# Earlier placement of the q/k Square activations on ScalarE, among the v copies and the z-projection weight splits, in the GDN projection block

A Trainium2 kernel in raw Bass, reviewed for correctness before it was run.

## The reference

~~~python
import jax, jax.numpy as jnp
from jax import lax
import numpy as np
D_MODEL = 1024
BATCH = 1
SEQ = 512
DEPTH = 2
N_A_LAYERS = DEPTH // 2
N_B_LAYERS = DEPTH - N_A_LAYERS
GDN_HEADS = 8
GDN_DK = 128
GDN_DV = 128
D_QK = GDN_HEADS * GDN_DK
D_VA = GDN_HEADS * GDN_DV
GDN_CONV_CH = 2 * D_QK + D_VA
GDN_IN = 2 * D_QK + 2 * D_VA + 2 * GDN_HEADS
CONV_WIDTH = 4
CHUNK = 64
MLA_HEADS = 8
Q_LORA = 512
KV_LORA = 256
D_NOPE = 128
D_ROPE = 64
D_V = 128
ROPE_THETA = 10000.0
Q_BLOCK = 128
N_EXPERTS = 64
TOP_K = 8
N_GROUPS = 8
TOPK_GROUPS = 4
D_EXPERT = 256
D_SHARED = 256
ROUTED_SCALE = 2.5
EXPERT_BLOCK = 128
DN_ALPHA = (2 * DEPTH) ** 0.25
DN_BETA = (8 * DEPTH) ** -0.25
EPS = 1e-6
LN_EPS = 1e-5
F32 = jnp.float32
kernel_name = 'yoco_gdn_mla_moe_deepnorm'
def layer_norm(x, g, b):
    xf = x.astype(F32)
    mu = jnp.mean(xf, -1, keepdims=True)
    var = jnp.mean(jnp.square(xf - mu), -1, keepdims=True)
    return ((xf - mu) * lax.rsqrt(var + LN_EPS) * g + b).astype(x.dtype)
def rms_norm(x, w):
    xf = x.astype(F32)
    return (xf * lax.rsqrt(jnp.mean(xf * xf, -1, keepdims=True) + EPS) * w).astype(x.dtype)
def l2_norm(x):
    return x * lax.rsqrt(jnp.sum(x * x, -1, keepdims=True) + EPS)
def rope_tables(L):
    inv = 1.0 / (ROPE_THETA ** (jnp.arange(0, D_ROPE, 2, dtype=F32) / D_ROPE))
    ang = jnp.arange(L, dtype=F32)[:, None] * inv[None, :]
    return jnp.cos(ang), jnp.sin(ang)
def apply_rope(x, cos, sin):
    x1, x2 = jnp.split(x.astype(F32), 2, axis=-1)
    return jnp.concatenate([x1 * cos - x2 * sin, x2 * cos + x1 * sin], -1).astype(x.dtype)
def causal_dwconv_silu(x, w):
    C = x.shape[-1]
    y = lax.conv_general_dilated(x, w[:, None, :].astype(x.dtype), window_strides=(1,),
                                 padding=[(CONV_WIDTH - 1, 0)],
                                 dimension_numbers=('NWC', 'WIO', 'NWC'),
                                 feature_group_count=C)
    return jax.nn.silu(y)
def chunk_gated_delta_rule(q, k, v, g, beta):
    B, L, H, DK = q.shape
    DV = v.shape[-1]
    N = L // CHUNK
    def chunks(t):
        t = t.reshape((B, N, CHUNK, H) + t.shape[3:])
        return jnp.moveaxis(t, (1, 3), (0, 2))
    q, k, v, g, beta = (chunks(t) for t in (q, k, v, g, beta))
    g = jnp.cumsum(g, axis=-1)
    pos = jnp.arange(CHUNK)
    incl = pos[:, None] >= pos[None, :]
    strict = pos[:, None] > pos[None, :]
    decay = jnp.exp(jnp.where(incl, g[..., :, None] - g[..., None, :], -jnp.inf))
    kb = k * beta[..., None]
    lower = jnp.where(strict, jnp.einsum('nbhid,nbhjd->nbhij', kb, k) * decay, 0.0)
    rhs = jnp.concatenate([v * beta[..., None], kb * jnp.exp(g)[..., None]], -1)
    sol = lax.linalg.triangular_solve(jnp.eye(CHUNK, dtype=F32) + lower, rhs,
                                      left_side=True, lower=True, unit_diagonal=True)
    u, w = sol[..., :DV], sol[..., DV:]
    attn = jnp.einsum('nbhid,nbhjd->nbhij', q, k) * decay
    def step(S, inp):
        qc, kc, uc, wc, gc, ac = inp
        v_new = uc - jnp.einsum('bhck,bhkv->bhcv', wc, S)
        o = (jnp.einsum('bhck,bhkv->bhcv', qc * jnp.exp(gc)[..., None], S)
             + jnp.einsum('bhij,bhjv->bhiv', ac, v_new))
        g_last = gc[..., -1:]
        S = (S * jnp.exp(g_last)[..., None]
             + jnp.einsum('bhck,bhcv->bhkv', kc * jnp.exp(g_last - gc)[..., None], v_new))
        return S, o
    S0 = jnp.zeros((B, H, DK, DV), F32)
    _, o = lax.scan(step, S0, (q, k, u, w, g, attn))
    return jnp.moveaxis(o, (0, 2), (1, 3)).reshape(B, L, H, DV)
def gated_deltanet(x, w_in, conv_w, A_log, dt_bias, onorm_w, w_out):
    B, L, _ = x.shape
    H = GDN_HEADS
    proj = x @ w_in
    qkv, z, a, b = jnp.split(proj, [GDN_CONV_CH, GDN_CONV_CH + D_VA, GDN_CONV_CH + D_VA + H], axis=-1)
    qkv = causal_dwconv_silu(qkv, conv_w)
    q, k, v = jnp.split(qkv, [D_QK, 2 * D_QK], axis=-1)
    q = l2_norm(q.reshape(B, L, H, GDN_DK).astype(F32)) * (GDN_DK ** -0.5)
    k = l2_norm(k.reshape(B, L, H, GDN_DK).astype(F32))
    v = v.reshape(B, L, H, GDN_DV).astype(F32)
    beta = jax.nn.sigmoid(b.astype(F32))
    g = -jnp.exp(A_log.astype(F32)) * jax.nn.softplus(a.astype(F32) + dt_bias.astype(F32))
    o = chunk_gated_delta_rule(q, k, v, g, beta)
    o = rms_norm(o, onorm_w) * jax.nn.silu(z.reshape(B, L, H, GDN_DV).astype(F32))
    return o.reshape(B, L, D_VA).astype(x.dtype) @ w_out
def shared_mla_kv(h, w_dkv, kv_norm_w, w_ukv, cos, sin):
    B, L, _ = h.shape
    ckv = h @ w_dkv
    c = rms_norm(ckv[..., :KV_LORA], kv_norm_w)
    k_rope = apply_rope(ckv[..., KV_LORA:], cos, sin)
    kv = (c @ w_ukv).reshape(B, L, MLA_HEADS, D_NOPE + D_V)
    return kv[..., :D_NOPE], k_rope, kv[..., D_NOPE:]
def mla_attention(x, w_dq, qnorm_w, w_uq, w_o, k_nope, k_rope, v, cos, sin):
    B, L, _ = x.shape
    q = (rms_norm(x @ w_dq, qnorm_w) @ w_uq).reshape(B, L, MLA_HEADS, D_NOPE + D_ROPE)
    q_nope = q[..., :D_NOPE]
    q_rope = apply_rope(q[..., D_NOPE:], cos[:, None], sin[:, None])
    nb = L // Q_BLOCK
    scale = (D_NOPE + D_ROPE) ** -0.5
    kpos = jnp.arange(L)
    def blocks(t):
        return jnp.moveaxis(t.reshape((B, nb, Q_BLOCK) + t.shape[2:]), 1, 0)
    def attend(args):
        qn, qr, i = args
        s = (jnp.einsum('bqhd,bkhd->bhqk', qn, k_nope)
             + jnp.einsum('bqhd,bkd->bhqk', qr, k_rope)).astype(F32) * scale
        qpos = i * Q_BLOCK + jnp.arange(Q_BLOCK)
        s = jnp.where(kpos[None, :] <= qpos[:, None], s, -jnp.inf)
        p = jax.nn.softmax(s, axis=-1).astype(v.dtype)
        return jnp.einsum('bhqk,bkhd->bqhd', p, v)
    o = lax.map(attend, (blocks(q_nope), blocks(q_rope), jnp.arange(nb)))
    return jnp.moveaxis(o, 0, 1).reshape(B, L, MLA_HEADS * D_V) @ w_o
def swiglu(x, wg, wu, wd):
    return (jax.nn.silu(x @ wg) * (x @ wu)) @ wd
def route(xf, w_router, bias):
    T = xf.shape[0]
    scores = jax.nn.sigmoid((xf @ w_router).astype(F32))
    biased = scores + bias.astype(F32)
    grouped = biased.reshape(T, N_GROUPS, N_EXPERTS // N_GROUPS)
    group_score = lax.top_k(grouped, 2)[0].sum(-1)
    _, top_groups = lax.top_k(group_score, TOPK_GROUPS)
    group_mask = jax.nn.one_hot(top_groups, N_GROUPS, dtype=F32).sum(1) > 0
    expert_mask = jnp.repeat(group_mask, N_EXPERTS // N_GROUPS, axis=-1)
    _, idx = lax.top_k(jnp.where(expert_mask, biased, -jnp.inf), TOP_K)
    w = jnp.take_along_axis(scores, idx, axis=-1)
    w = w / (w.sum(-1, keepdims=True) + 1e-20) * ROUTED_SCALE
    return idx, w
def routed_experts(xf, idx, w, w_gate, w_up, w_down):
    T, D = xf.shape
    A = T * TOP_K
    n_blocks = -(-A // EXPERT_BLOCK) + N_EXPERTS
    flat_e = idx.reshape(A)
    order = jnp.argsort(flat_e)
    e_sorted = flat_e[order]
    counts = jnp.bincount(flat_e, length=N_EXPERTS)
    padded = (counts + EXPERT_BLOCK - 1) // EXPERT_BLOCK * EXPERT_BLOCK
    pad_end = jnp.cumsum(padded)
    pad_start = pad_end - padded
    start = jnp.cumsum(counts) - counts
    dest = pad_start[e_sorted] + jnp.arange(A) - start[e_sorted]
    slot_tok = jnp.full((n_blocks * EXPERT_BLOCK,), T, jnp.int32).at[dest].set((order // TOP_K).astype(jnp.int32))
    slot_w = jnp.zeros((n_blocks * EXPERT_BLOCK,), F32).at[dest].set(w.reshape(A)[order])
    block_e = jnp.minimum(jnp.searchsorted(pad_end, jnp.arange(n_blocks) * EXPERT_BLOCK, side='right'),
                          N_EXPERTS - 1)
    x_pad = jnp.concatenate([xf, jnp.zeros((1, D), xf.dtype)], axis=0)
    def step(acc, inp):
        tok, wt, e = inp
        y = swiglu(x_pad[tok], w_gate[e], w_up[e], w_down[e]).astype(F32) * wt[:, None]
        return acc.at[tok].add(y), None
    acc, _ = lax.scan(step, jnp.zeros((T + 1, D), F32),
                      (slot_tok.reshape(n_blocks, EXPERT_BLOCK), slot_w.reshape(n_blocks, EXPERT_BLOCK), block_e))
    return acc[:T]
def moe_ffn(x, w_router, router_bias, w_gate, w_up, w_down, ws_gate, ws_up, ws_down):
    B, L, D = x.shape
    xf = x.reshape(B * L, D)
    idx, w = route(xf, w_router, router_bias)
    y = routed_experts(xf, idx, w, w_gate, w_up, w_down) + swiglu(xf, ws_gate, ws_up, ws_down).astype(F32)
    return y.astype(x.dtype).reshape(B, L, D)
def setup_inputs(seed: int = 0) -> dict:
    key = jax.random.key(seed)
    keys = iter(jax.random.split(key, 40))
    D = D_MODEL
    NA, NB = N_A_LAYERS, N_B_LAYERS
    def nrm(shape, scale):
        return jax.random.normal(next(keys), shape, F32) * scale
    def gain(shape):
        return 1.0 + nrm(shape, 0.02)
    a_col_scale = jnp.concatenate([jnp.ones((2 * D_QK,), F32), jnp.full((D_VA,), DN_BETA, F32),
                                   jnp.ones((D_VA + 2 * GDN_HEADS,), F32)])
    dt = jnp.exp(jax.random.uniform(next(keys), (NA, GDN_HEADS), F32,
                                    minval=float(np.log(1e-3)), maxval=float(np.log(1e-1))))
    ukv_col_scale = jnp.tile(jnp.concatenate([jnp.ones((D_NOPE,), F32), jnp.full((D_V,), DN_BETA, F32)]), MLA_HEADS)
    return {
        'x': jax.random.normal(next(keys), (BATCH, SEQ, D), F32),
        'a_w_in': nrm((NA, D, GDN_IN), D ** -0.5) * a_col_scale,
        'a_conv_w': nrm((NA, CONV_WIDTH, GDN_CONV_CH), CONV_WIDTH ** -0.5),
        'a_A_log': jnp.log(jax.random.uniform(next(keys), (NA, GDN_HEADS), F32, minval=1.0, maxval=16.0)),
        'a_dt_bias': dt + jnp.log(-jnp.expm1(-dt)),
        'a_onorm_w': gain((NA, GDN_DV)),
        'a_w_out': nrm((NA, D_VA, D), D_VA ** -0.5 * DN_BETA),
        'b_w_dq': nrm((NB, D, Q_LORA), D ** -0.5),
        'b_qnorm_w': gain((NB, Q_LORA)),
        'b_w_uq': nrm((NB, Q_LORA, MLA_HEADS * (D_NOPE + D_ROPE)), Q_LORA ** -0.5),
        'b_w_o': nrm((NB, MLA_HEADS * D_V, D), (MLA_HEADS * D_V) ** -0.5 * DN_BETA),
        'kv_w_dkv': nrm((D, KV_LORA + D_ROPE), D ** -0.5),
        'kv_norm_w': gain((KV_LORA,)),
        'kv_w_ukv': nrm((KV_LORA, MLA_HEADS * (D_NOPE + D_V)), KV_LORA ** -0.5) * ukv_col_scale,
        'ln1_g': gain((DEPTH, D)),
        'ln1_b': nrm((DEPTH, D), 0.02),
        'ln2_g': gain((DEPTH, D)),
        'ln2_b': nrm((DEPTH, D), 0.02),
        'moe_w_router': nrm((DEPTH, D, N_EXPERTS), D ** -0.5),
        'moe_router_bias': nrm((DEPTH, N_EXPERTS), 0.01),
        'moe_w_gate': nrm((DEPTH, N_EXPERTS, D, D_EXPERT), D ** -0.5),
        'moe_w_up': nrm((DEPTH, N_EXPERTS, D, D_EXPERT), D ** -0.5),
        'moe_w_down': nrm((DEPTH, N_EXPERTS, D_EXPERT, D), D_EXPERT ** -0.5 * DN_BETA),
        'moe_ws_gate': nrm((DEPTH, D, D_SHARED), D ** -0.5),
        'moe_ws_up': nrm((DEPTH, D, D_SHARED), D ** -0.5),
        'moe_ws_down': nrm((DEPTH, D_SHARED, D), D_SHARED ** -0.5 * DN_BETA),
    }
def reference(x, a_w_in, a_conv_w, a_A_log, a_dt_bias, a_onorm_w, a_w_out,
              b_w_dq, b_qnorm_w, b_w_uq, b_w_o, kv_w_dkv, kv_norm_w, kv_w_ukv,
              ln1_g, ln1_b, ln2_g, ln2_b, moe_w_router, moe_router_bias,
              moe_w_gate, moe_w_up, moe_w_down, moe_ws_gate, moe_ws_up, moe_ws_down):
    L = x.shape[1]
    cos, sin = rope_tables(L)
    h = x
    k_nope = k_rope = v = None
    for layer in range(DEPTH):
        if layer < N_A_LAYERS:
            i = layer
            mix = gated_deltanet(h, a_w_in[i], a_conv_w[i], a_A_log[i], a_dt_bias[i], a_onorm_w[i], a_w_out[i])
        else:
            i = layer - N_A_LAYERS
            mix = mla_attention(h, b_w_dq[i], b_qnorm_w[i], b_w_uq[i], b_w_o[i], k_nope, k_rope, v, cos, sin)
        h = layer_norm(DN_ALPHA * h + mix, ln1_g[layer], ln1_b[layer])
        ffn = moe_ffn(h, moe_w_router[layer], moe_router_bias[layer], moe_w_gate[layer], moe_w_up[layer],
                      moe_w_down[layer], moe_ws_gate[layer], moe_ws_up[layer], moe_ws_down[layer])
        h = layer_norm(DN_ALPHA * h + ffn, ln2_g[layer], ln2_b[layer])
        if layer == N_A_LAYERS - 1:
            k_nope, k_rope, v = shared_mla_kv(h, kv_w_dkv, kv_norm_w, kv_w_ukv, cos, sin)
    return h
_drawn_inputs = setup_inputs
def setup_inputs(seed=0):
    import zlib
    import numpy as np
    out = dict(_drawn_inputs(seed))
    spreads = {}
    factors = {'b_qnorm_w': 8.0, 'kv_norm_w': 8.0}
    for name, (base, spread) in spreads.items():
        noise = np.random.default_rng([zlib.crc32(name.encode()), seed]).standard_normal(out[name].shape)
        drawn = base * np.exp(spread * noise) if base else spread * noise
        out[name] = __import__('jax').numpy.asarray(drawn.astype(out[name].dtype))
    for name, factor in factors.items():
        out[name] = (out[name] * factor).astype(out[name].dtype)
    return out
~~~

## The kernel before

This version passed the check below.

Parts that the change does not touch are left out, as marked.

~~~python
from contextlib import ExitStack
import numpy as np
import concourse.bass as bass
from concourse import mybir
F32 = mybir.dt.float32
F32R = mybir.dt.float32r
U32 = mybir.dt.uint32
I32 = mybir.dt.int32
ALU = mybir.AluOpType
ACT = mybir.ActivationFunctionType
AX = mybir.AxisListType
P = 128
T = 512
TT = T // P
D = 1024
KD = D // P
H = 8
HG = 4
CHUNK = 128
CHUNKS = P // CHUNK
CONV = 4
N_QKV = 3 * H
Q_LORA = 512
KQ = Q_LORA // P
KV_LORA = 256
KC = KV_LORA // P
D_ROPE = 64
RH = D_ROPE // 2
QH = P + D_ROPE
E = 64
GROUPS = 8
PER = E // GROUPS
TOP_GROUPS = 4
FE = 256
RING = 6
SLOTS_IN_RING = 12
EXPERT_SLOTS = ((0, 1, 2), (6, 7, 8), (3, 4, 5), (9, 10, 11))
UNIT = 2048
HALF = UNIT // 2
LOADED = 32
CAP = P
ROWS_MOVED = (64, 80, P)
SLOTS = CAP // 2
CH_GU = 4
CH = 1024
ROUTED_SCALE = 2.5
ALPHA = 4 ** 0.25
EPS = 1e-6
LN_EPS = 1e-5
NEG = -3.0e38
LEVELS = 7
ATT_SCALE = QH ** -0.5
(C_ID, C_CUM, C_INCL, C_AFTER, C_ONES, C_CAUSAL, C_TOK, C_LOW, C_M0, C_MT) = range(10)
N_CONST = C_MT + LEVELS
# ... lines 55 to 80 left out
def build(nc, a, out):
    ctx = ExitStack()
    with ctx:
        def sb(name, shape, dt=F32, scope=ctx):
            return scope.enter_context(nc.sbuf_tensor(name, shape, dt))
        def sem(name):
            return Count(ctx.enter_context(nc.semaphore(name)))
        def sb_both(name, shape, scope=ctx):
            with nc.sbuf_tensor(name + "_r", shape, F32R) as as_f32r:
                pass
            return sb(name, shape, scope=scope), as_f32r
        bank = [ctx.enter_context(nc.psum_tensor(f"bank{i}", [P, 512], F32)) for i in range(8)]
        h_rows = nc.dram_tensor("h_rows", (T, D + E), F32).ap()
        moe_sum = nc.dram_tensor("moe_sum", (T, D), F32).ap()
        gain_row = nc.dram_tensor("gain_row", (2, TT, H, P), F32).ap()
# ... lines 96 to 162 left out
        UNIT_OUT, UNIT_ROUTER, UNIT_SHARED, UNIT_EXPERT = [0, 0], [0, 0], [0, 0], [0, 0]
# ... lines 164 to 189 left out
        UNIT_DKV = len(units)
        DKV = (KV_LORA + D_ROPE) // 2
        for j in range(2):
            add_unit(rows_pk(a["kv_w_dkv"], DKV * j, DKV), DKV, ckv_ready, TT, next_slot())
        UNIT_DQ = len(units)
        for j in range(2):
            add_unit(rows_pk(a["b_w_dq"][0], 256 * j, 256), 256, cq_ready, TT * (j + 1), next_slot())
        UNIT_UKV = len(units)
        for j in range(2):
            add_unit(rows_kp(a["kv_w_ukv"], 1024 * j, 1024), 1024, ukv_ready, 8 * (j + 1), next_slot())
        UNIT_UQ = len(units)
# ... lines 201 to 252 left out
                n = 2 * tt + half
                act.wait_ge(tr_ready.sem, tr_ready.base + n + 1)
                nc.scalar.copy(hT[:, half * 4:half * 4 + 4, tt * P:(tt + 1) * P], heads(bank[n % 2][:, :])).then_inc(tr_copied.sem, 1)
        y_rows = ring[:, 6:8, :].rearrange("p a (b d) -> p (a b) d", d=D)
        def pe_rows(pe, tt):
            pe.wait_ge(ln_done.sem, ln_done.base + tt + 1)
            for half in range(2):
                n = 2 * tt + half
                if n >= 2:
                    pe.wait_ge(hT_copied.sem, hT_copied.base + n - 1)
                for j in range(4):
                    last = nc.tensor.transpose(bank[6 + half][:, j * P:(j + 1) * P], resid_block(tt, 4 * half + j), ident)
                last.then_inc(hT_ready.sem, 1)
        def act_rows(act, tt):
            for half in range(2):
                n = 2 * tt + half
                act.wait_ge(hT_ready.sem, hT_ready.base + n + 1)
                nc.scalar.copy(hT[:, half * 4:half * 4 + 4, tt * P:(tt + 1) * P], heads(bank[6 + half][:, :])).then_inc(hT_copied.sem, 1)
        def act_store_rows(act, tt):
            link(act, "act", nc.scalar.copy(y_rows[:, tt, :].rearrange("p (k q) -> p k q", k=KD), resid[:, tt, :].rearrange("p (q k) -> p k q", k=KD)))
            act.dma_start(h_rows[tt * P:(tt + 1) * P, 0:D], y_rows[:, tt, :]).then_inc(rows_stored.sem, 16)
        def pe_router(pe, layer, tt):
            if tt == 0:
                unit_wait(pe, UNIT_ROUTER[layer])
            w = unit_flat(UNIT_ROUTER[layer], KD * E).rearrange("p (k e) -> p k e", e=E)
            for k in range(KD):
                if k % 4 == 0:
                    pe.wait_ge(hT_copied.sem, hT_copied.base + 2 * tt + k // 4 + 1)
                last = nc.tensor.matmul(bank[2][:, tt * E:(tt + 1) * E], lhsT=hT[:, k, tt * P:(tt + 1) * P], rhs=w[:, k, :], start=k == 0, stop=k == KD - 1)
            if tt == TT - 1:
                last.then_inc(router_ready.sem, 1)
        def resid_block(tt, k):
            return resid[:, tt, :].rearrange("p (q k) -> p k q", k=KD)[:, k, :]
        ln_done = sem("ln_done")
        shift_done = sem("shift_done")
        trT_copied = sem("trT_copied")
        var_ready = sem("var_ready")
        std_ready = sem("std_ready")
        def dve_layer_norm(v, tt, stats, gain, bias):
            s = stats[:, tt, :]
            for half in range(2):
                last = nc.vector.bn_stats(s[:, 6 * half:6 * half + 6], resid[:, tt, half * 512:(half + 1) * 512])
            link(v, "dve", last)
            nc.vector.bn_aggr(s[:, 12:14], s[:, 0:12]).then_inc(var_ready.sem, 1)
            v.wait_ge(std_ready.sem, std_ready.base + tt + 1)
            link(v, "dve", nc.vector.reciprocal(s[:, 14:15], s[:, 14:15]))
            r = resid[:, tt, :]
            link(v, "dve", nc.vector.scalar_tensor_tensor(out=r, in0=r, scalar=s[:, 12:13], in1=gain[:, :], op0=ALU.subtract, op1=ALU.mult))
            nc.vector.scalar_tensor_tensor(out=r, in0=r, scalar=s[:, 14:15], in1=bias[:, :], op0=ALU.mult, op1=ALU.add).then_inc(ln_done.sem, 1)
        def act_layer_norm(act, tt, stats):
            act.wait_ge(var_ready.sem, var_ready.base + tt + 1)
            nc.scalar.activation(stats[:, tt, 14:15], stats[:, tt, 13:14], ACT.Sqrt, bias=eps_col[:, 1:2]).then_inc(std_ready.sem, 1)
        gdn = ExitStack()
        qkT, qkT_r = sb_both("qkT", [P, 2 * H, T], scope=gdn)
        v_tok = sb("v_tok", [P, TT, H, P], scope=gdn)
        z_gate = ring[:, 6:8, :].rearrange("p a (b d) -> p (a b) d", d=D)
        g_tok = sb("g_tok", [P, TT, H], scope=gdn)
        beta = sb("beta", [P, TT, H], scope=gdn)
        k_gain = sb("k_gain", [P, TT, H], scope=gdn)
        k_norm = sb("k_norm", [P, TT, H], scope=gdn)
        q_gain = sb("q_gain", [P, TT, H], scope=gdn)
        q_gain2 = sb("q_gain2", [P, TT, H], scope=gdn)
        o_rms = sb("o_rms", [P, TT, H], scope=gdn)
        onorm = sb("onorm", [P, 1], scope=gdn)
        proj = ExitStack()
        w_ab = sb("w_ab", [P, KD, 2 * H], scope=proj)
        conv_rows = sb("conv_rows", [CONV * N_QKV, P], scope=proj)
        conv_w = sb("conv_w", [P, CONV, N_QKV], scope=proj)
        a_log = sb("a_log", [P, H], scope=proj)
        dt_bias = sb("dt_bias", [P, H], scope=proj)
        conv_out = sb("conv_out", [P, 2, T], scope=proj)
        conv_act = sb("conv_act", [P, 2, T], scope=proj)
        squares = conv_out
        hT_h = sb("hT_h", [P, KD, T], F32R, scope=proj)
        hT_l = sb("hT_l", [P, KD, T], F32R, scope=proj)
        qkv_h = sb("qkv_h", [P, 2, KD // 2, P], F32R, scope=proj)
        qkv_l = sb("qkv_l", [P, 2, KD // 2, P], F32R, scope=proj)
        gate_in = sb("gate_in", [P, TT, H], scope=proj)
        gate_abs = sb("gate_abs", [P, TT, H], scope=proj)
        one_row = sb("one_row", [P, 2 * H - 1 + P], scope=proj)
        sums = sb("sums", [P, T], scope=proj)
        sum_cols = sb("sum_cols", [P, TT, 2 * H], scope=proj)
        x_in = [sem(f"x_in{i}") for i in range(TT)]
        const_in = sem("const_in")
        convw_ready = sem("convw_ready")
        ab_ready = sem("ab_ready")
        ab_act = sem("ab_act")
        ab_dve = sem("ab_dve")
        conv_done = sem("conv_done")
        hT_hi = sem("hT_hi")
        first_half_used = sem("first_half_used")
        silu_done = sem("silu_done")
        squared = sem("squared")
        side_ready = sem("side_ready")
        sums_ready = sem("sums_ready")
        sums_copied = sem("sums_copied")
        eps_set = sem("eps_set")
        v_copied = sem("v_copied")
        z_done = sem("z_done")
        z_used = sem("z_used")
        SMALL_0 = 16 * 4
        qkv_bank = (bank[4], bank[5], bank[0])
        def qkv_cols(c, part):
            u, half = divmod(c, 2)
            return unit_cols(u)[:, 4 * part:4 * part + 4, half * P:(half + 1) * P]
        def act_qkv_hi(act, c, parts):
            for part in parts:
                if c % 2 == 0 and part == 0:
                    unit_wait(act, c // 2)
                if c >= 1 and part == 0:
                    act.wait_ge(first_half_used.sem, first_half_used.base + c)
                elif c >= 1:
                    act.wait_ge(qkv_ready.sem, qkv_ready.base + c)
                nc.scalar.copy(qkv_h[:, part, :, :], qkv_cols(c, part)).then_inc(qkv_w_hi.sem, 1)
        def dve_qkv_lo(v, c, parts):
            for part in parts:
                v.wait_ge(qkv_w_hi.sem, qkv_w_hi.base + 2 * c + part + 1)
                nc.vector.tensor_tensor(qkv_l[:, part, :, :], qkv_cols(c, part), qkv_h[:, part, :, :].bitcast(F32), ALU.subtract).then_inc(qkv_w_lo.sem, 1)
        def z_cols(n):
            half, k = divmod(n, KD)
            slot = slot_of(12 + 2 * half)
            return ring[:, slot:slot + 2, k * 256:(k + 1) * 256]
        z_first = ring_r[:, 8, :].rearrange("p (n c) -> p n c", c=512)
        def z_parts(n):
            if n < 2:
                return z_first[:, 2 * n, :], z_first[:, 2 * n + 1, :]
            return [w[:, n % 2, :, :].rearrange("p a b -> p (a b)") for w in (qkv_h, qkv_l)]
        def two_halves(ap):
            return ap.rearrange("p (u b) -> p u b", u=2)
        def z_bank(half, tt):
            return bank[(1, 2, 3, 4, 5, 0, 7, 1)[TT * half + tt]]
        def act_z_hi(act, n):
            half, k = divmod(n, KD)
            if k == 0:
                unit_wait(act, 12 + 2 * half)
                unit_wait(act, 13 + 2 * half)
            if n < 2:
                pass
            elif n < 4:
                used = first_half_used if n == 2 else qkv_ready
                act.wait_ge(used.sem, used.base + N_QKV)
            elif (n - 2) % KD == KD - 1:
                act.wait_ge(z_ready.sem, z_ready.base + TT * ((n - 2) // KD + 1))
            else:
                act.wait_ge(z_used.sem, z_used.base + (n - 2) // KD * (KD - 1) + (n - 2) % KD + 1)
            nc.scalar.copy(two_halves(z_parts(n)[0]), z_cols(n)).then_inc(qkv_w_hi.sem, 1)
        def dve_z_lo(v, n):
            v.wait_ge(qkv_w_hi.sem, qkv_w_hi.base + 2 * N_QKV + n + 1)
            high, low = z_parts(n)
            nc.vector.tensor_tensor(two_halves(low), z_cols(n), two_halves(high).bitcast(F32), ALU.subtract).then_inc(qkv_w_lo.sem, 1)
        with nc.Block(name="gdn_projections") as block:
            @block.sync
            def _(sp):
                sp.dma_start(const[:, :, :], a["const"].rearrange("p (n q) -> p n q", q=P)).then_inc(const_in.sem, 16)
                for tt in range(TT):
                    sp.dma_start(resid[:, tt, :], a["x"][0, tt * P:(tt + 1) * P, :]).then_inc(x_in[tt].sem, 16)
                load_units(sp, 0, 16 + RING)
                nxt[0] = 16 + RING
            @block.scalar
            def _(act):
                act.dma_start(w_ab[:, :, :], rows_pk(a["a_w_in"][0], 4096, 2 * H)).then_inc(small_in.sem, 16)
                act.dma_start(conv_rows[:, :], a["a_conv_w"][0].rearrange("j (c p) -> (j c) p", p=P)).then_inc(small_in.sem, 16)
                act.dma_start(a_log[:, :], a["a_A_log"][0].partition_broadcast(P)).then_inc(small_in.sem, 16)
                act.dma_start(dt_bias[:, :], a["a_dt_bias"][0].partition_broadcast(P)).then_inc(small_in.sem, 16)
                for n in range(2 * TT):
                    tt, half = divmod(n, 2)
                    act.wait_ge(tr_ready.sem, tr_ready.base + n + 1)
                    k, tok = slice(4 * half, 4 * half + 4), slice(tt * P, (tt + 1) * P)
                    nc.scalar.copy(hT[:, k, tok], heads(bank[n % 2][:, :]))
                    nc.scalar.copy(hT_h[:, k, tok], heads(bank[n % 2][:, :])).then_inc(hT_hi.sem, 1)
                act_qkv_hi(act, 0, range(2))
                act.wait_ge(small_in.sem, small_in.base + SMALL_0)
                nc.scalar.activation(a_log[:, :], a_log[:, :], ACT.Exp).then_inc(ab_act.sem, 1)
                act.wait_ge(ab_ready.sem, ab_ready.base + 1)
                nc.scalar.activation(beta[:, :, :], bank[2][:, 0:TT * 16].rearrange("p (t c) -> p t c", c=16)[:, :, H:16],
                                         ACT.Exp, scale=-1.0).then_inc(ab_act.sem, 1)
                act.wait_ge(ab_dve.sem, ab_dve.base + 1)
                link(act, "act", nc.scalar.activation(gate_abs[:, :, :], gate_in[:, :, :], ACT.Abs))
                link(act, "act", nc.scalar.activation(gate_abs[:, :, :], gate_abs[:, :, :], ACT.Exp, scale=-1.0))
                nc.scalar.activation(gate_abs[:, :, :], gate_abs[:, :, :], ACT.Ln, bias=1.0).then_inc(ab_act.sem, 1)
                def copy_v(h):
                    act.wait_ge(side_ready.sem, side_ready.base + h + 1)
                    nc.scalar.copy(v_tok[:, :, h, :], heads(bank[6 + h % 2][:, :])).then_inc(v_copied.sem, 1)
                act.wait_ge(eps_set.sem, eps_set.base + 2)
                act_qkv_hi(act, 1, [0])
                for c in range(N_QKV):
                    if c + 1 < N_QKV:
                        act_qkv_hi(act, c + 1, [1])
                    if c + 2 < N_QKV:
                        act_qkv_hi(act, c + 2, [0])
                    elif c + 2 == N_QKV:
                        act_z_hi(act, 0)
                        act_z_hi(act, 1)
                    act.wait_ge(conv_done.sem, conv_done.base + c + 1)
                    if c >= 2 * H + 2:
                        act.wait_ge(side_ready.sem, side_ready.base + c - 2 * H - 1)
                    dst = qkT[:, c, :] if c < 2 * H else conv_act[:, c % 2, :]
                    nc.scalar.activation(dst, conv_out[:, c % 2, :], ACT.Silu).then_inc(silu_done.sem, 1)
                    if c >= 2 * H + 2:
                        copy_v(c - 2 - 2 * H)
                act_z_hi(act, 2)
                copy_v(H - 2)
                act_z_hi(act, 3)
                copy_v(H - 1)
                for n in range(4, 2 * KD):
                    for c in range(2 * n - 6 if n > 4 else 0, min(2 * n - 4, 2 * H)):
                        if c >= 2:
                            act.wait_ge(sums_ready.sem, sums_ready.base + c - 1)
                        nc.scalar.activation(squares[:, c % 2, :], qkT[:, c, :], ACT.Square).then_inc(squared.sem, 1)
                    act_z_hi(act, n)
                act.wait_ge(sums_copied.sem, sums_copied.base + 2)
                nc.scalar.activation(k_norm[:, :, :], sum_cols[:, :, H:], ACT.Sqrt)
                act.wait_ge(sums_copied.sem, sums_copied.base + 3)
                nc.scalar.activation(q_gain[:, :, :], q_gain2[:, :, :], ACT.Sqrt, scale=float(P))
            @block.tensor
            def _(pe):
                pe.wait_ge(const_in.sem, const_in.base + 16)
                pe_transpose_tokens(pe, resid_block, lambda tt, half: pe.wait_ge(x_in[tt].sem, x_in[tt].base + 16))
                pe.wait_ge(small_in.sem, small_in.base + SMALL_0)
                nc.tensor.transpose(bank[3][:, 0:CONV * N_QKV], conv_rows[:, :], const[0:CONV * N_QKV, C_ID, 0:CONV * N_QKV]).then_inc(convw_ready.sem, 1)
                pe.wait_ge(tr_copied.sem, tr_copied.base + 2 * TT)
                for tt in range(TT):
                    for k in range(KD):
                        last = nc.tensor.matmul(bank[2][:, tt * 16:(tt + 1) * 16], lhsT=hT[:, k, tt * P:(tt + 1) * P], rhs=w_ab[:, k, :],
                                                start=k == 0, stop=k == KD - 1)
                last.then_inc(ab_ready.sem, 1)
                def transpose_v(h):
                    c = 2 * H + h
                    pe.wait_ge(silu_done.sem, silu_done.base + c + 1)
                    if h >= 2:
                        pe.wait_ge(v_copied.sem, v_copied.base + h - 1)
                    for tt in range(TT):
                        last = nc.tensor.transpose(bank[6 + h % 2][:, tt * P:(tt + 1) * P], conv_act[:, c % 2, tt * P:(tt + 1) * P], ident)
                    last.then_inc(side_ready.sem, 1)
                def sum_squares(c):
                    pe.wait_ge(squared.sem, squared.base + c + 1)
                    if c == 0:
                        pe.wait_ge(v_copied.sem, v_copied.base + H)
                    nc.tensor.matmul(bank[6][:, :], lhsT=one_row[:, 2 * H - 1 - c:2 * H - 1 - c + P], rhs=squares[:, c % 2, :], start=c == 0, stop=c == 2 * H - 1).then_inc(sums_ready.sem, 1)
                def transpose_sums():
                    pe.wait_ge(sums_copied.sem, sums_copied.base + 1)
                    for tt in range(TT):
                        last = nc.tensor.transpose(bank[6][:, tt * P:(tt + 1) * P], sums[:, tt * P:(tt + 1) * P], ident)
                    last.then_inc(sums_ready.sem, 1)
                for c in range(N_QKV):
                    if c >= 3:
                        pe.wait_ge(conv_done.sem, conv_done.base + c - 2)
                    out = qkv_bank[c % 3][:, :]
                    for part in range(2):
                        pe.wait_ge(qkv_w_lo.sem, qkv_w_lo.base + 2 * c + part + 1)
                        for j in range(4):
                            k = 4 * part + j
                            nc.tensor.matmul(out, lhsT=qkv_l[:, part, j, :], rhs=hT_h[:, k, :], start=k == 0, stop=False)
                            nc.tensor.matmul(out, lhsT=qkv_h[:, part, j, :], rhs=hT_l[:, k, :], start=False, stop=False)
                            last = nc.tensor.matmul(out, lhsT=qkv_h[:, part, j, :], rhs=hT_h[:, k, :], start=False, stop=k == KD - 1)
                        last.then_inc(qkv_ready.sem if part else first_half_used.sem, 1)
                    if c > 2 * H:
                        transpose_v(c - 1 - 2 * H)
                for n in range(2 * KD):
                    half, k = divmod(n, KD)
                    pe.wait_ge(qkv_w_lo.sem, qkv_w_lo.base + 2 * N_QKV + n + 1)
                    for tt in range(TT):
                        if k == 0 and half == 0 and tt == TT - 1:
                            pe.wait_ge(conv_done.sem, conv_done.base + N_QKV - 2)
                        elif k == 0 and half == 1:
                            if tt < 2:
                                pe.wait_ge(conv_done.sem, conv_done.base + N_QKV - 1 + tt)
                            elif tt == TT - 1:
                                pe.wait_ge(z_done.sem, z_done.base + 1)
                        out, tok = z_bank(half, tt)[:, :], slice(tt * P, (tt + 1) * P)
                        wh, wl = z_parts(n)
                        nc.tensor.matmul(out, lhsT=hT_l[:, k, tok], rhs=wh, start=k == 0, stop=False)
                        nc.tensor.matmul(out, lhsT=hT_h[:, k, tok], rhs=wl, start=False, stop=False)
                        last = nc.tensor.matmul(out, lhsT=hT_h[:, k, tok], rhs=wh, start=False, stop=k == KD - 1)
                        if k == KD - 1:
                            last.then_inc(z_ready.sem, 1)
                        elif tt == TT - 1:
                            last.then_inc(z_used.sem, 1)
                    if n == 0:
                        transpose_v(H - 1)
                        pe.wait_ge(eps_set.sem, eps_set.base + 4)
                    if n < H:
                        sum_squares(2 * n)
                        sum_squares(2 * n + 1)
                    elif n == H + 1:
                        transpose_sums()
            @block.vector
            def _(v):
                for n in range(2 * TT):
                    tt, half = divmod(n, 2)
                    v.wait_ge(hT_hi.sem, hT_hi.base + n + 1)
                    k, tok = slice(4 * half, 4 * half + 4), slice(tt * P, (tt + 1) * P)
                    nc.vector.tensor_tensor(hT_l[:, k, tok], heads(bank[n % 2][:, :]), hT_h[:, k, tok].bitcast(F32), ALU.subtract).then_inc(tr_copied.sem, 1)
                dve_qkv_lo(v, 0, range(2))
                v.wait_ge(convw_ready.sem, convw_ready.base + 1)
                link(v, "dve", nc.vector.tensor_copy(conv_w[:, :, :], bank[3][:, 0:CONV * N_QKV].rearrange("p (j c) -> p j c", c=N_QKV)))
                v.wait_ge(ab_ready.sem, ab_ready.base + 1)
                ab = bank[2][:, 0:TT * 16].rearrange("p (t c) -> p t c", c=16)
                v.wait_ge(ab_act.sem, ab_act.base + 2)
                nc.vector.tensor_tensor(gate_in[:, :, :], ab[:, :, 0:H], dt_bias[:, :].unsqueeze(1).to_broadcast([P, TT, H]), ALU.add).then_inc(ab_dve.sem, 1)
                link(v, "dve", nc.vector.tensor_single_scalar(beta[:, :, :], beta[:, :, :], 1.0, ALU.add))
                link(v, "dve", nc.vector.reciprocal(beta[:, :, :], beta[:, :, :]))
                v.wait_ge(ab_act.sem, ab_act.base + 3)
                link(v, "dve", nc.vector.scalar_tensor_tensor(out=gate_in[:, :, :], in0=gate_in[:, :, :], scalar=0.0, in1=gate_abs[:, :, :], op0=ALU.max, op1=ALU.add))
                link(v, "dve", nc.vector.scalar_tensor_tensor(out=g_tok[:, :, :], in0=gate_in[:, :, :], scalar=-1.0, in1=a_log[:, :].unsqueeze(1).to_broadcast([P, TT, H]), op0=ALU.mult, op1=ALU.mult))
                def copy_z(half):
                    for tt in range(TT):
                        v.wait_ge(z_ready.sem, z_ready.base + TT * half + tt + 1)
                        nc.vector.tensor_copy(z_gate[:, tt, half * 512:(half + 1) * 512], z_bank(half, tt)[:, :]).then_inc(z_done.sem, 1)
                def copy_sums():
                    v.wait_ge(sums_ready.sem, sums_ready.base + 2 * H)
                    nc.vector.tensor_copy(sums[:, :], bank[6][:, :]).then_inc(sums_copied.sem, 1)
                def norms():
                    v.wait_ge(sums_ready.sem, sums_ready.base + 2 * H + 1)
                    nc.vector.tensor_scalar(sum_cols[:, :, :], heads(bank[6][:, :])[:, :, 0:2 * H], 1.0, EPS, ALU.mult, ALU.add).then_inc(sums_copied.sem, 1)
                    v.wait_ge(sums_copied.sem, sums_copied.base + 2)
                    link(v, "dve", nc.vector.reciprocal(q_gain2[:, :, :], sum_cols[:, :, 0:H]))
                    nc.vector.tensor_single_scalar(q_gain2[:, :, :], q_gain2[:, :, :], 1.0 / (P * P), ALU.mult).then_inc(sums_copied.sem, 1)
                    link(v, "dve", nc.vector.reciprocal(k_gain[:, :, :], sum_cols[:, :, H:]))
                    nc.vector.tensor_tensor(k_gain[:, :, :], k_gain[:, :, :], beta[:, :, :], ALU.mult)
                dve_qkv_lo(v, 1, [0])
                for c in range(N_QKV):
                    if c + 1 < N_QKV:
                        dve_qkv_lo(v, c + 1, [1])
                    v.wait_ge(qkv_ready.sem, qkv_ready.base + c + 1)
                    if c >= 2:
                        v.wait_ge(silu_done.sem, silu_done.base + c - 1)
                    x, y = qkv_bank[c % 3], conv_out[:, c % 2, :]
                    link(v, "dve", nc.vector.tensor_scalar(y, x[:, :], conv_w[:, CONV - 1, c:c + 1], None, ALU.mult))
                    for back in range(1, CONV):
                        if back == CONV - 1 and c + 2 < N_QKV:
                            dve_qkv_lo(v, c + 2, [0])
                        elif back == CONV - 1:
                            dve_z_lo(v, c + 2 - N_QKV)
                        w = conv_w[:, CONV - 1 - back, c:c + 1]
                        ins = nc.vector.scalar_tensor_tensor(out=y[:, back:T], in0=x[:, 0:T - back], scalar=w, in1=y[:, back:T], op0=ALU.mult, op1=ALU.add)
                        if back < CONV - 1:
                            link(v, "dve", ins)
                    ins.then_inc(conv_done.sem, 1)
                for n in range(2, 2 * KD):
                    dve_z_lo(v, n)
                    if n == KD + 1:
                        copy_z(0)
                        copy_sums()
                    elif n == KD + 3:
                        norms()
                copy_z(1)
            @block.gpsimd
            def _(pool):
                nc.gpsimd.memset(eps_col[:, 0:1], EPS).then_inc(eps_set.sem, 1)
                nc.gpsimd.memset(eps_col[:, 1:2], LN_EPS).then_inc(eps_set.sem, 1)
                nc.gpsimd.memset(one_row[:, :], 0.0).then_inc(eps_set.sem, 1)
                pool.wait_ge(eps_set.sem, eps_set.base + 3)
                nc.gpsimd.memset(one_row[:, 2 * H - 1:2 * H], 1.0).then_inc(eps_set.sem, 1)
        proj.close()
        core = ExitStack()
        def pair(name):
            return [sb(f"{name}{g}", [P, HG, P], scope=core) for g in range(2)]
        def spare(j):
            return [heads(hT[:, j + g, :]) for g in range(2)]
        sym, upper, diag, sdec = spare(0), spare(2), spare(4), spare(6)
        X, Y, prod_vnew, keg_wT, k_dec, state, eg_row = (pair(n) for n in ("X", "Y", "prod_vnew", "keg_wT", "k_dec", "state", "eg_row"))
        attnT, S = ([pair(f"{n}{b}_") for b in range(2)] for n in ("attnT", "S"))
        masked = [pair(f"masked{b}_") for b in range(2)]
        gcol = sb("gcol", [P, TT, H], scope=core)
        ecol = sb("ecol", [P, 2, TT, H], scope=core)
        eg_last = sb("eg_last", [P, 2, 2, HG, CHUNKS], scope=core)
        core_sems = {n: sem(n) for n in (
            "cols_ready", "cols_exp", "cols_copied", "rows_ready", "arg_done", "sym_done", "upper_done", "kq_ready", "kq_done", "b_ready", "w_scaled", "diag_done",
            "xy_done", "mask_done", "prod_ready", "prod_copied", "y_ready", "y_copied", "xy_ready", "ktok_ready", "k_scaled", "v_scaled", "q_decayed",
            "uw_ready", "uw_copied", "ws_ready", "vnew_done", "scan_ready", "state_decayed", "state_done", "o_copied")}
        (cols_ready, cols_exp, cols_copied, rows_ready, arg_done, sym_done, upper_done, kq_ready, kq_done, b_ready, w_scaled, diag_done,
         xy_done, mask_done, prod_ready, prod_copied, y_ready, y_copied, xy_ready, ktok_ready, k_scaled, v_scaled, q_decayed,
         uw_ready, uw_copied, ws_ready, vnew_done, scan_ready, state_decayed, state_done, o_copied) = core_sems.values()
        NS = 2 * TT
        LV = LEVELS - 1
        gated_ready, onorm_in = sem("gated_ready"), sem("onorm_in")
        rms_in, rms_out, gate_open, gated_hi = after(silu_done, N_QKV), after(side_ready, H), after(squared, 2 * H), after(conv_done, N_QKV)
        def dve_rms_gain(v, tiles):
            link(v, "dve", nc.vector.reciprocal(o_rms[:, tiles, :], o_rms[:, tiles, :]))
            link(v, "dve", nc.vector.tensor_tensor(o_rms[:, tiles, :], o_rms[:, tiles, :], q_gain[:, tiles, :], ALU.mult))
        def dve_rms(v, tt):
            o = v_tok[:, tt, :, :]
            link(v, "dve", nc.vector.tensor_tensor(o, o, o_rms[:, tt, :].unsqueeze(2).to_broadcast([P, H, P]), ALU.mult))
        def dve_gate(v, tt):
            o = v_tok[:, tt, :, :]
            v.wait_ge(gate_open.sem, gate_open.base + tt + 1)
            nc.vector.tensor_tensor(o, o, heads(z_gate[:, tt, :]), ALU.mult).then_inc(gated_ready.sem, 1)
        qk_of = qkT[:, :, :].rearrange("p (a h) t -> p a h t", a=2)
        def ev(s, c):
            tt, g = divmod(s, 2)
            return 2 * CHUNKS * tt + 2 * c + g
        def hv(s, half):
            tt, g = divmod(s, 2)
            return 4 * tt + 2 * half + g
        def lev(s, level, per):
            tt, g = divmod(s, 2)
            return 2 * per * tt + 2 * level + g
        def tile(s):
            tt, g = divmod(s, 2)
            return tt, g, slice(tt * P, (tt + 1) * P), [bank[4 * g + i] for i in range(4)]
        def both(tt):
            return [2 * tt, 2 * tt + 1]
        def kq_bank(s, half):
            return tile(s)[3][1 + half if s < 2 else 0]
        def b_bank(s):
            return tile(s)[3][3 if s < 2 else 0]
        def per_head(ap):
            return ap.unsqueeze(2).to_broadcast([P, HG, P])
        row_parts = keg_wT[0][0:H, :, :]
# ... lines 663 to 665 left out
        with nc.Block(name="gdn_delta_rule") as block:
# ... lines 667 to 685 left out
            def _(pe):
# ... lines 687 to 762 left out
                def from_state(s, c):
                    tt, g, tok, b = tile(s)
                    R, C = slice(c * CHUNK, (c + 1) * CHUNK), slice(tt * P + c * CHUNK, tt * P + (c + 1) * CHUNK)
# ... lines 766 to 781 left out
                def from_values(s, c):
                    tt, g, tok, b = tile(s)
                    R = slice(c * CHUNK, (c + 1) * CHUNK)
# ... lines 785 to 820 left out
            def _(act):
# ... lines 822 to 842 left out
                for tt in range(TT):
# ... lines 844 to 863 left out
                    for c in range(CHUNKS):
                        R = slice(c * CHUNK, (c + 1) * CHUNK)
# ... lines 866 to 872 left out
            def _(v):
# ... lines 874 to 932 left out
                for tt in range(TT):
# ... lines 934 to 963 left out
                    for c in range(CHUNKS):
                        R = slice(c * CHUNK, (c + 1) * CHUNK)
# ... lines 966 to 1223 left out
        LOOP = (E - 8) // 4
        def moe(layer):
# ... lines 1226 to 1272 left out
            U = UNIT_EXPERT[layer]
            US = UNIT_SHARED[layer]
# ... lines 1275 to 1518 left out
            def dve_route(v, while_tokens_turn):
                L = lambda ins: link(v, "dve", ins)
# ... lines 1521 to 1525 left out
                tt_(pairs_hi[:, :, :], b8[:, :, 0:4], b8[:, :, 4:8], ALU.max)
                L(tt_(pairs_lo[:, :, :], b8[:, :, 0:4], b8[:, :, 4:8], ALU.min))
                tt_(four_hi[:, :, :], pairs_hi[:, :, 0:2], pairs_hi[:, :, 2:4], ALU.max)
                tt_(four_lo[:, :, :], pairs_hi[:, :, 0:2], pairs_hi[:, :, 2:4], ALU.min)
                L(tt_(four_tmp[:, :, :], pairs_lo[:, :, 0:2], pairs_lo[:, :, 2:4], ALU.max))
                L(tt_(four_lo[:, :, :], four_lo[:, :, :], four_tmp[:, :, :], ALU.max))
                gs = group_score[:, :, :].rearrange("p t g -> p (t g)").unsqueeze(2)
                gt = group_tmp[:, :, :].rearrange("p t g -> p (t g)").unsqueeze(2)
                tt_(gs, four_hi[:, :, 0:1], four_hi[:, :, 1:2], ALU.max)
                tt_(gt, four_hi[:, :, 0:1], four_hi[:, :, 1:2], ALU.min)
                L(tt_(four_tmp[:, :, 0:1], four_lo[:, :, 0:1], four_lo[:, :, 1:2], ALU.max))
                L(tt_(gt, gt, four_tmp[:, :, 0:1], ALU.max))
# ... lines 1538 to 1568 left out
            def dve_counts(v):
                L = lambda ins: link(v, "dve", ins)
# ... lines 1571 to 1651 left out
            OVER_SLOTS = (6, 7, 10)
# ... lines 1653 to 2024 left out
        NA = TT * H
# ... lines 2026 to 2312 left out
def kernel(**inputs):
# ... lines 2314 to 2319 left out
    a = {name: nc.dram_tensor(f"in_{name}", v.shape, mybir.dt.from_np(v.dtype), kind="ExternalInput").ap() for name, v in arrays.items()}
    out = nc.dram_tensor("out", (1, T, D), F32, kind="ExternalOutput").ap()
# ... lines 2322 to 2325 left out
~~~

## The change

The change lets ScalarE square the q and k channels sooner, so that TensorE's column sums of squares do not wait behind later weight splits. A helper, `square_pair(n)`, issues two Square activations. Pair 0 now follows `copy_v(H - 2)`, pair 1 follows `copy_v(H - 1)`, and pair `n - 2` precedes `act_z_hi(act, n)` from n = 4. The arithmetic, the buffers and the semaphore thresholds stay as they were.

~~~diff
--- before.py
+++ after.py
@@ -449,17 +449,22 @@
                     dst = qkT[:, c, :] if c < 2 * H else conv_act[:, c % 2, :]
                     nc.scalar.activation(dst, conv_out[:, c % 2, :], ACT.Silu).then_inc(silu_done.sem, 1)
                     if c >= 2 * H + 2:
                         copy_v(c - 2 - 2 * H)
-                act_z_hi(act, 2)
-                copy_v(H - 2)
-                act_z_hi(act, 3)
-                copy_v(H - 1)
-                for n in range(4, 2 * KD):
-                    for c in range(2 * n - 6 if n > 4 else 0, min(2 * n - 4, 2 * H)):
+                def square_pair(n):
+                    for c in (2 * n, 2 * n + 1):
                         if c >= 2:
                             act.wait_ge(sums_ready.sem, sums_ready.base + c - 1)
                         nc.scalar.activation(squares[:, c % 2, :], qkT[:, c, :], ACT.Square).then_inc(squared.sem, 1)
+                act_z_hi(act, 2)
+                copy_v(H - 2)
+                square_pair(0)
+                act_z_hi(act, 3)
+                copy_v(H - 1)
+                square_pair(1)
+                for n in range(4, 2 * KD):
+                    if n - 2 < H:
+                        square_pair(n - 2)
                     act_z_hi(act, n)
                 act.wait_ge(sums_copied.sem, sums_copied.base + 2)
                 nc.scalar.activation(k_norm[:, :, :], sum_cols[:, :, H:], ACT.Sqrt)
                 act.wait_ge(sums_copied.sem, sums_copied.base + 3)
~~~

## The check

The check is the build for the chip, then a run in the instruction-level simulator with its race detector on. The run must end, and the outputs must be finite and agree with the reference within bounds. The ways it can end:

A. it passes
B. a data race: two accesses to the same memory (SBUF, PSUM or DRAM) that nothing orders, a PSUM bank conflict among them
C. a semaphore race: a wait that different increments can meet, or an increment or clear that is not ordered with a wait and can change what the wait sees
D. deadlock or hang: instructions wait on each other for ever, whether the build finds the cycle, the simulator stops, or the run times out
E. NaN or inf turns up in an output or on the way
F. wrong values: finite, but they differ from the reference by more than the check allows
G. a read of memory that was never written or still holds another tile's data, or an access out of bounds
H. the build refuses the kernel: no space, an operand or instruction that the hardware rules do not allow, or a check of the builder such as low-precision accumulation
I. the chip stops the program with an error

## The review, before the run

**Coverage.** The old loop issued c = 0..3 at n = 4, then two per trip up to c = 15 at n = 10. The new code issues pair 0, pair 1, then pairs 2..7 for n = 4..9, guarded by `if n - 2 < H`. That is c = 0..15, each once and in order, so `squared` still ends at base + 16. The later `after(squared, 2 * H)` base stays right.

**Deadlock.**
- Pair 0 has no wait.
- Pair 1 waits for `sums_ready` 1 and 2, from `sum_squares(0)` and `sum_squares(1)` in PE trip n = 0. `sum_squares(0)` needs `v_copied` at H, and `copy_v(H - 1)` precedes pair 1 on ScalarE.
- `copy_v(H - 1)` needs `transpose_v(H - 1)`. That follows the n = 0 z matmuls, whose weights were split inside the conv loop. Nothing there needs pair 1.
- In general, pair n-2 waits for sums up to 2(n-2), issued in PE trip n-3. That trip needs `act_z_hi(n-3)` and pair n-3, both earlier on ScalarE.
- `act_z_hi(4)` waits for `z_used` 3, which is PE trip 2. Before it PE needs squares 2 and 3, which are pair 1.
- At n = 9, pair 7 waits for sums 13 and 14 (PE trip 6). `act_z_hi(9)` then waits for `z_ready` 4, from the z matmuls of trip 7. Those precede `sum_squares(14)`.
- DVE's `copy_sums` waits for 16 sums after `dve_z_lo(9)`, and all 16 are reachable. No cycle was found.

**Semaphores.** Each semaphore keeps one incrementing engine here. ScalarE's highest `sums_ready` wait is 14, below `transpose_sums`' increment to 17. No wait can be met by the wrong increment.

**Bank 6.** The v copies read it and the sums write it. `pe.wait_ge(v_copied.sem, v_copied.base + H)` still separates them. Squares touch no PSUM.

**`squares`, the doubtful buffer.** `squares = conv_out`, so Square 0 and Square 1 overwrite the inputs of the last two Silu activations.
- DVE's conv writes are closed by `act.wait_ge(conv_done.sem, conv_done.base + c + 1)`, which reaches 24 before Silu 23.
- Slot 0 is fully closed. `copy_v(6)` waits for `side_ready` 7, whose `transpose_v(6)` waited for `silu_done` 23, so Silu 22 has completed.
- Slot 1 is weaker. Previously `copy_v(7)` stood before the first Square, and its `side_ready` 8 implied `silu_done` 24. Square 1 now runs before that wait. The waits passed in between (`first_half_used` 24, `side_ready` 6 and 7) prove only Silu 23 of 24.
- So Silu 23's read of `conv_out[:, 1, :]` and Square 1's write of it are ordered by ScalarE's queue alone.
- This is a write after a read on one strictly FIFO engine. `copy_v(5)`, `act_z_hi(2)`, `copy_v(6)` and Square 0 stand between them, so the write cannot overtake the read. The Trainium skill's VectorE page reports the stale hazard without a semaphore for read-after-write, which this is not.
- The remaining risk is a race detector that asks for a semaphore even for a same-engine write after a read. The visible code has no other unlinked case that would settle this.

**Reuse within squares.** c and c + 2 share a slot. The wait for `sums_ready` at c - 1 shows that PE consumed c - 2, and transitively that the older Square completed.

**Read of `qkT`.** Square 0 and Square 1 read the outputs of Silu 0 and Silu 1. Their completion is proven by the chain `silu_done` → DVE conv → `conv_done`. The same holds for every channel up to 15, since conv 17 and later waited for them.

**z split buffers.** `act_z_hi` order and waits are unchanged. `qkv_h` reuse is still gated by `first_half_used`, `qkv_ready`, `z_used` and `z_ready`.

**Numerics, shapes, build.** The instructions, operands and PE accumulation order are identical. There is no new allocation, and each read buffer is written first. `square_pair` closes over `act`, which is in scope.

**Least trusted place.** Square 1 over Silu 23's input in `conv_out[:, 1, :]`.

Chances: A 0.68, B 0.24, C 0.01, D 0.03, E 0.005, F 0.015, G 0.005, H 0.01, I 0.005.

Forecast: A

## The result

The version failed with a data race.

~~~text
RaceCondition: Single-core race (core 0)
WRITE(conv_out) without proper synchronization with prior op READ(conv_out) which is Activation instruction #104, but this WRITE is only synchronized with Activation instructions through #103.
Prior Instruction I-330 : ACT Activation wait:S[side_ready]>=6 out=[dt.float32@conv_act_set+512:[[1024, 128], [1, 512]]] in=[dt.float32@conv_out_set+512:[[1024, 128], [1, 512]], 0, 1, 0] func=ActivationFunctionType.Silu  update:S[silu_done]++1
Current Instruction I-338 : ACT Activation out=[dt.float32@conv_out_set+512:[[1024, 128], [1, 512]]] in=[dt.float32@qkT_set+512:[[8192, 128], [1, 512]], 0, 1, 0] func=ActivationFunctionType.Square  update:S[squared]++1
~~~

## The repair

A later version passed the same check. Against the failing version:

~~~diff
--- before.py
+++ after.py
@@ -448,18 +448,20 @@
                         act.wait_ge(side_ready.sem, side_ready.base + c - 2 * H - 1)
                     dst = qkT[:, c, :] if c < 2 * H else conv_act[:, c % 2, :]
                     nc.scalar.activation(dst, conv_out[:, c % 2, :], ACT.Silu).then_inc(silu_done.sem, 1)
                     if c >= 2 * H + 2:
                         copy_v(c - 2 - 2 * H)
                 def square_pair(n):
                     for c in (2 * n, 2 * n + 1):
                         if c >= 2:
                             act.wait_ge(sums_ready.sem, sums_ready.base + c - 1)
+                        else:
+                            act.wait_ge(silu_done.sem, silu_done.base + N_QKV - 1 + c)
                         nc.scalar.activation(squares[:, c % 2, :], qkT[:, c, :], ACT.Square).then_inc(squared.sem, 1)
                 act_z_hi(act, 2)
                 copy_v(H - 2)
                 square_pair(0)
                 act_z_hi(act, 3)
                 copy_v(H - 1)
                 square_pair(1)
                 for n in range(4, 2 * KD):
                     if n - 2 < H:
~~~

## Why

The fault is that Square 1 overwrites the input of Silu 23 and no semaphore wait on ScalarE before that write covers that Silu's completion. The Squares write `squares[:, c % 2, :]`, and `squares = conv_out`. Square 0 therefore writes slot 0, which Silu 22 reads, and Square 1 writes slot 1, which Silu 23 reads.

The message identifies both sides. The prior instruction waits for `side_ready` to reach 6. The Silu loop waits for `side_ready.base + c - 2 * H - 1`, so with H = 8 and a base of 0 this is c = 23. It reads `conv_out_set+512`, which is slot 1, as 23 % 2 requires. The current instruction reads `qkT_set+512`, which is channel 1, and writes `conv_out_set+512`. That is the second half of `square_pair(0)`.

After the change ScalarE issues these instructions in this order: Silu 23, `copy_v(5)`, `act_z_hi(act, 2)`, `copy_v(6)`, Square 0, Square 1. The waits between Silu 23 and Square 1 prove the following:

- `copy_v(5)` waits for `side_ready` at base + 6, and `act_z_hi(act, 2)` waits for `first_half_used` at base + 24. The second is a PE count that follows the weight splits, so it says nothing of Silu 23.
- `copy_v(6)` waits for `side_ready` at base + 7. That increment follows `transpose_v(6)`, which waited for `silu_done` at base + 2·8 + 6 + 1 = 23, the completion of Silu 22. It also waited for `v_copied` at base + 5, the completion of `copy_v(4)`.

`copy_v(4)` stands directly before Silu 23 on ScalarE. This fits the tool's statement that the write is synchronized through #103 while the read is #104. Slot 0 was covered, so Square 0 passed and Square 1 was reported.

In the earlier version `copy_v(H - 1)` stood before every Square. It waits for `side_ready` at base + 8, which follows `transpose_v(7)`, and that waited for `silu_done` at base + 24. The ordering of Square 1 after Silu 23 came as a by-product of that wait. Placing pair 0 before `copy_v(H - 1)` removed it. The change altered no threshold and no count.

The repair adds an `else` branch to `square_pair` for c = 0 and c = 1: `act.wait_ge(silu_done.sem, silu_done.base + N_QKV - 1 + c)`. With N_QKV = 24 the thresholds are 23 and 24. The wait at 24 before Square 1 is the one that removes the race, because it states that all 24 Silu activations have completed. It cannot deadlock: Silu 23 stands earlier in the same queue and does not depend on the Squares.

By the trace above, the wait at 23 before Square 0 repeats what `copy_v(6)` already proves. No run separates the two thresholds.

The repair is a real ordering, not a way of silencing the check. It supplies the dependence that was missing and leaves pair 0 at its early place. The remaining lines of the diff are context.

The text shown does not give the tool's numbering rule. That #103 is `copy_v(4)` is an inference from the chain of waits.

## On a chip

Harm on a chip looks unlikely: the Trainium skill's PSUM page calls the ScalarE queue strict FIFO, and by the code four other ScalarE instructions stand between the Silu and the Square, two of them, the v copies, waiting on PE transposes. If the write did come early, Silu 23 would read wrong data for the last v head. This is inferred from that page and the code order; no chip run is shown.

## The review in hindsight

The review found the exact pair: "Silu 23's read of `conv_out[:, 1, :]` and Square 1's write of it are ordered by ScalarE's queue alone." It showed that slot 0 was closed and slot 1 was not, and named this the least trusted place. It then chose A.

The step that went wrong is "This is a write after a read on one strictly FIFO engine", with the conclusion that "the write cannot overtake the read." That argues how the hardware would behave, while the check asks whether a wait orders the two accesses. The review named a stricter detector as the remaining risk and gave B 0.24, but its forecast rested on queue order counting for a write after a read, which nothing shown had tested.

The review also noted that "The visible code has no other unlinked case that would settle this" and treated it as neutral. It pointed towards B. The shown code waits even between two writes of one engine: `pool.wait_ge(eps_set.sem, eps_set.base + 3)` stands between two Pool memsets of `one_row`. The earlier version also had `silu_done` 24 proven before Square 1. A passing version that had the proof, and a change that drops it, is reason to forecast the race.

## What to carry to other kernels

When instructions move earlier within one engine's stream, list the waits they used to stand behind and work out which buffer reuse each wait proved, through other engines too. For an aliased scratch buffer, check for each slot whether its last reader's completion is proven; here slot 0 kept its proof and slot 1 lost it. This race detector did not accept queue order on one engine as ordering a write after a read, so look for a wait that proves the reader's completion, directly or through other engines; here a wait on the reader's own semaphore was the repair that passed.
